# A change to a kernel

A Trainium2 kernel in raw Bass. Each change is traced through the code before it is run; then its result is given, and at the end why.

## The inputs

From the reference program:

~~~python
D_MODEL = 1024
BATCH = 1
SEQ = 256
DEPTH = 2
HEAD_DIM = 64
HEADS_PER_GROUP = 8
DILATION_GROUPS = ((128, 1), (512, 4), (2048, 16))
N_GROUPS = len(DILATION_GROUPS)
N_ATTN_HEADS = N_GROUPS * HEADS_PER_GROUP
QKV_WIDTH = N_ATTN_HEADS * HEAD_DIM
ATTN_OUT = HEADS_PER_GROUP * HEAD_DIM
CONV_WIDTH = D_MODEL
CONV_K = 3
D_FF = ((8 * D_MODEL // 3) + 127) // 128 * 128
IN_WIDTH = 3 * QKV_WIDTH + 3 * CONV_WIDTH + 2 * D_MODEL
NUM_BUCKETS = 32
MAX_DISTANCE = 2048
BLOCK = 128
N_SUB = 3
EPS = 1e-6
NEG_INF = -1e30
DEPTH_2 = 1
CHUNK = 64
N_HEADS = 16
N_KV_HEADS = 4
WINDOW = 128
WINDOW_CHUNKS = WINDOW // CHUNK
N_BUCKETS = 32
MAX_DISTANCE_2 = 128
LRU_WIDTH = D_MODEL
LRU_BLOCKS = 16
LRU_BLOCK = LRU_WIDTH // LRU_BLOCKS
CONV_WIDTH_2 = 4
LRU_C = 8.0
D_FF_2 = 2816
RMS_EPS = 1e-6
Q_W = N_HEADS * HEAD_DIM
KV_W = N_KV_HEADS * HEAD_DIM
IN_W = Q_W + 2 * KV_W + 2 * LRU_WIDTH
N_BRANCHES = 2
NEG_INF_2 = -1e30
_drawn_inputs = setup_inputs
def setup_inputs(seed=0):
    out = dict(first_inputs(seed))
    for name, value in second_inputs(seed + 1).items():
        if name != "x":
            out[name + "_2"] = value
    return out
def setup_inputs(seed=0):
    import zlib
    import numpy as np
    out = dict(_drawn_inputs(seed))
    spreads = {}
    factors = {'rg_a_b_2': 4.374, 'attn_sinks_2': 8.0, 'ffn2_post_g_2': 3.552}
    for name, (base, spread) in spreads.items():
        noise = np.random.default_rng([zlib.crc32(name.encode()), seed]).standard_normal(out[name].shape)
        drawn = base * np.exp(spread * noise) if base else spread * noise
        out[name] = __import__('jax').numpy.asarray(drawn.astype(out[name].dtype))
    for name, factor in factors.items():
        out[name] = (out[name] * factor).astype(out[name].dtype)
    return out
~~~

## The kernel

This version passes the check below. Parts that the changes do not touch are left out, as marked.

~~~python
import itertools
import math
from contextlib import ExitStack
import concourse.bass as bass
from concourse import mybir
F32 = mybir.dt.float32
F32R = mybir.dt.float32r
ALU = mybir.AluOpType
ACT = mybir.ActivationFunctionType
AX = mybir.AxisListType.X
P = 128
T = 256
D = 1024
KC = D // P
# ... lines 15 to 57 left out
def slot_tables():
    slot, prev, full, last, free = [], [], [], {}, {}
    raws = [16, 16, 16]
    for s, kind in enumerate(STAGES):
        for k in range(UNITS[kind]):
# ... lines 63 to 68 left out
            prev.append(last.get(c, -1))
            last[c] = n
# ... lines 71 to 134 left out
def build(nc, a, out):
    ctx = ExitStack()
    with ctx:
        def sb(name, shape, dt=F32, where=None):
            return (where or ctx).enter_context(nc.sbuf_tensor(name, shape, dt))
        def sem(name):
            return ctx.enter_context(nc.semaphore(name))
# ... lines 142 to 182 left out
            S = sb("S", [P, 2, 768], F32, r)
# ... lines 184 to 207 left out
        with ExitStack() as r:
            oH2 = sb("oH2", [P, KC, T], F32R, r)
            oL2 = sb("oL2", [P, KC, T], F32R, r)
# ... lines 211 to 244 left out
        def norm_tiles(A):
            return (xn_a, ub_a) if A in (1, 4, 7, 8) else (xn_b, ub_b)
        def gains(A):
            if A < 6:
                return nsc[:, :], modt[:, 0:8]
            g = V_G2 + 16 * (A - 6)
            return vec[:, g:g + 8], None
        def raw_of(n):
            w = raw[:, n % 3, :]
            if n in SWAPPED:
                return w.rearrange("p (m e f) -> p m e f", e=2, f=HD)[:, :, ::-1, :]
            return w
        def paired(n, w):
            return w.rearrange("p (m e f) -> p m e f", e=2, f=HD) if n in SWAPPED else w
        def parts_of(n):
            c = SLOT[n]
            return (hi[:, c, :], lo[:, c, :]) if c < 3 else (w3[:, 0, :], w3[:, 1, :])
        hs = f3[:, :].rearrange("p (t f) -> p t f", t=2)
        sg = f1[:, :].rearrange("p (t f) -> p t f", t=2)
        PA = ctx.enter_context(nc.psum_tensor("PA", [P, 1024], F32))
        PB = ctx.enter_context(nc.psum_tensor("PB", [P, 1024], F32))
        PC = ctx.enter_context(nc.psum_tensor("PC", [P, 2048], F32))
        prod = [PA[:, 0:512], PA[:, 512:1024], PC[:, 1536:2048]]
        both = [PA[:, :], PC[:, 0:1024], PC[:, 1024:2048]]
# ... lines 269 to 275 stand in the diff
            home = raw[:, u, :] if u < 4 else early[:, (1, 2, 4, 5)[u - 4], :]
            return home.rearrange("p (k f) -> p k f", k=KC)
        gate_hi = oH1[:, :, :].rearrange("p c t -> p (c t)")
        gate_lo = oL1[:, :, :].rearrange("p c t -> p (c t)")
        def pair(i):
            return PB if i % 2 else PA
        def turned(i):
            return pair(i)[:, :].rearrange("p (t x) -> p t x", t=2)[:, :, 0:UC].rearrange("p t (f q) -> p t f q", f=2)
        def by_tile(h):
            return h.rearrange("p f (t q) -> p t f q", t=2)
        raw_full = [sem(f"raw_full{i}") for i in range(4)]
        ada_full2 = sem("ada_full2")
        ada_in = [sem(f"ada_in{i}") for i in range(4)]
        ada_d, ada_p, ada_used = sem("ada_d"), sem("ada_p"), sem("ada_used")
        first_low = sem("first_low")
        hi_done, lo_done, unit_done = sem("hi_done"), sem("lo_done"), sem("unit_done")
        gu0_done, d_done = sem("gu0_done"), sem("d_done")
        sil_done, h32_done, hT_done = sem("sil_done"), sem("h32_done"), sem("hT_done")
        hH_done, hL_done = sem("hH_done"), sem("hL_done")
        x_in, x_done, sq_done, std_done = sem("x_in"), sem("x_done"), sem("sq_done"), sem("std_done")
        xn_done, tn_done, ua_done, ud_done = sem("xn_done"), sem("tn_done"), sem("ua_done"), sem("ud_done")
        nh_done, nl_done = sem("nh_done"), sem("nl_done")
        rs_done = sem("rs_done")
        gc_done = sem("gc_done")
        mod_done, mods_rdy = sem("mod_done"), sem("mods_rdy")
        gate_h, gate_l = sem("gate_h"), sem("gate_l")
# ... lines 302 to 308 stand in the diff
        sg_done, m32_done = sem("sg_done"), sem("m32_done")
        mH_done, mL_done = sem("mH_done"), sem("mL_done")
        c_full, c_turned = sem("c_full"), sem("c_turned")
        in_full, rel_full, ones_rdy = sem("in_full"), sem("rel_full"), sem("ones_rdy")
        const_done, rowsT, vec_done, cs_done = sem("const_done"), sem("rowsT"), sem("vec_done"), sem("cs_done")
        lines_mm, lines_sb, lines_out = sem("lines_mm"), sem("lines_sb"), sem("lines_out")
        xc_done, rg_mm, gl_done = sem("xc_done"), sem("rg_mm"), sem("gl_done")
        lru_a, lru_v = sem("lru_a"), sem("lru_v")
        wrg_zero, wrg_full, sink_full = sem("wrg_zero"), sem("wrg_full"), sem("sink_full")
        b_rdy, kq_done, ks_done, cp_done = sem("b_rdy"), sem("kq_done"), sem("ks_done"), sem("cp_done")
        lam_a, lam_v = sem("lam_a"), sem("lam_v")
        out_full = sem("out_full")
        ada_v = a["ada_w"].rearrange("l (k p) f -> l p k f", p=P)
        wg_v = a["ffn_w_gate"].rearrange("l j (k p) f -> (l j) p k f", p=P)
        wu_v = a["ffn_w_up"].rearrange("l j (k p) f -> (l j) p k f", p=P)
        wd_v = a["ffn_w_down"].rearrange("l j (i f p) d -> (l j) i p f d", p=P, f=2)
        win_v = a["w_in"].rearrange("l (k p) f -> l p k f", p=P)
        wco_v = a["w_conv_out"].rearrange("l (k p) f -> l p k f", p=P)
        wao_v = a["w_attn_out"].rearrange("l (k p) f -> l p k f", p=P)
        wo_v = a["w_o"].rearrange("l (k p) f -> l p k f", p=P)
        ffn2_v = [tuple([a[f"ffn{n}_w1_2"].rearrange("l (k p) f -> l p k f", p=P),
                         a[f"ffn{n}_w3_2"].rearrange("l (k p) f -> l p k f", p=P),
                         a[f"ffn{n}_w2_2"].rearrange("l (i f p) d -> l i p f d", p=P, f=2)])
                  for n in (1, 2)]
# ... lines 333 to 341 left out
        def tail_banks(tail, wide):
            n, out_ = 0, []
            for kind, j in tail:
                if kind == "ya" and wide:
                    out_.append(PC[:, 0:1024])
# ... lines 347 to 367 left out
        def _(sp):
# ... lines 369 to 379 left out
            def load_ada(unit):
                if unit is None:
# ... lines 382 to 468 left out
        def _(gp):
# ... lines 470 to 515 left out
            for l in range(DEPTH):
                load_gate(3 * l + 1)
                for h in range(8):
                    load_bias(h, 1, (nl_done, (3 * l + 1) * 8 + 8) if h < 2 else (lg_done, l * STEPS + 4 * (h // 2) + h % 2 - 1))
# ... lines 520 to 532 left out
            for h in range(8):
                load_bias(h, 2, (nl_done, 7 * 8 + 8) if h < 2 else (lg_done, 2 * STEPS + 2 * h - 2))
            load_gate(8)
        @block.scalar
        def _(act):
            A = nc.scalar.activation
            def split(n):
# ... lines 540 to 542 left out
                A(paired(n, parts_of(n)[0]), raw_of(n), ACT.Copy).then_inc(hi_done, 1)
# ... lines 544 to 547 left out
            def gate_high(p):
                act.wait_ge(ada_used, ada_no(p, 11) + 1)
                A(gate_hi, acc[:, 2 * D:3 * D], ACT.Copy).then_inc(gate_h, 1)
# ... lines 551 to 569 left out
            def post_of(s, t):
                return (("p", s, t), lambda h: PC[:, t * D + h * 512:t * D + (h + 1) * 512],
# ... lines 572 to 580 left out
            def apply(Aq, t, between=None):
# ... lines 582 to 588 left out
                def evict(c):
                    return A(ub[:, c, :], PC[:, t * D + c * P:t * D + (c + 1) * P], ACT.Identity,
                             scale=gain[:, c:c + 1], bias=(z8 if shift is None else shift)[:, c:c + 1])
                def high(j):
                    who, count = evicted(Aq, t, j)
                    act.wait_ge(ua_done if who == "act" else ud_done, count)
                    A(nh[:, 2 * j:2 * j + 2, t * P:(t + 1) * P], ub[:, 2 * j:2 * j + 2, :], ACT.Copy)\
# ... lines 596 to 605 left out
                if between is not None:
# ... lines 607 to 657 left out
            def ffn(s, fo):
                b = BASE[s]
                def silu(i, t):
# ... lines 661 to 664 left out
                    if s - 1 in BARE:
# ... lines 666 to 668 left out
                        A(sg[:, t, :], pair(i)[:, t * 512:t * 512 + UC], ACT.Silu, scale=rstd[:, E:E + 1])\
                            .then_inc(sil_done, 1)
                    else:
                        A(sg[:, t, :], pair(i)[:, t * 512:t * 512 + UC], ACT.Silu).then_inc(sil_done, 1)
                def hidden(i):
# ... lines 674 to 676 left out
                    A(by_tile(hid(cH, i)), turned(i), ACT.Copy).then_inc(hH_done, 2)
                def hidden_tile(i, t):
                    act.wait_ge(hT_done, (fo * NG + i) * 2 + t + 1)
                    A(by_tile(hid(cH, i))[:, t], turned(i)[:, t], ACT.Copy).then_inc(hH_done, 1)
# ... lines 681 to 699 left out
                silu(NG - 1, 1)
                A(spare[:, :], eps[:, 0:1], ACT.Sqrt)
                hidden_tile(NG - 1, 0)
                if s < 8:
                    split(b + (34 if s == 6 else 33))
                hidden_tile(NG - 1, 1)
            def weights_out(blk, st0, s):
                nb = len(parts(blk, s)) * width(blk, s) // P
                act.wait_ge(t_done, st0 + s + 1)
                if s >= 2:
                    act.wait_ge(av_done, st0 // 2 + s // 2 if blk == 1 else 16 + s - 1)
                if nb == 6 and s % 2:
                    A(weights_t(s, 4, 6), PT[:, 4 * P:6 * P], ACT.Copy)
                    nb = 4
                A(weights_t(s, 0, nb), PT[:, 0:nb * P], ACT.Copy).then_inc(pt_done, 1)
            def exps(blk, st0, s):
                act.wait_ge(lg_done, st0 + s + 1)
                if blk == 1:
                    L = S[:, s % 2, 0:3 * width(1, s)]
                    A(L, L, ACT.Exp, bias=negm[:, s % 4, 0:1], accum_out=ssum[:, s % 4, 0:1]).then_inc(ex_done, 1)
                else:
                    for e in range(2):
                        i = A(logits2(s)[:, e, :], logits2(s)[:, e, :], ACT.Exp,
                              bias=negm[:, s % 4, e:e + 1], accum_out=ssum[:, s % 4, e:e + 1])
# ... lines 724 to 730 stand in the diff
                    last = n == len(units) - 1
                    if n == 0:
                        per_chunk()
                    if last:
                        split(b + n + 3)
                    after(b + n)
                    if kind == "yc" and not last:
                        split(b + n + 3)
                    if kind in ("ga", "gc"):
                        dst = to_gate(kind, j)
                        if gbias is None:
                            A(dst[:, :], banks[n], ACT.Sigmoid).then_inc(sg_done, 1)
                        else:
                            for m in range(2):
                                c = gbias + (KC if kind == "ga" else 0) + 2 * j + m
                                i = A(dst[:, m * T:(m + 1) * T], banks[n][:, m * T:(m + 1) * T],
                                      ACT.Sigmoid, bias=vec[:, c:c + 1])
                            i.then_inc(sg_done, 1)
                    elif kind == "yc":
                        act.wait_ge(m32_done, n0 + j + 1)
                        A(mH[:, 2 * j:2 * j + 2, :].rearrange("p c t -> p (c t)"), m32[:, :], ACT.Copy)\
                            .then_inc(mH_done, 1)
                    if last:
                        split(b + n + 4)
# ... lines 755 to 803 left out
            def mixer(s, l):
                b = BASE[s]
                for n in range(6):
                    after(b + n)
                    if n % 2:
                        for t in range(2):
                            i = A(v1[:, t, n // 2 * 512:(n // 2 + 1) * 512], pair(1 - n // 2 % 2)[:, t * 512:(t + 1) * 512],
                                  ACT.Copy)
                        i.then_inc(v_done, 1)
                    split(b + n + 3)
                for n in range(12):
                    after(b + 6 + n)
                    A((k1 if n % 2 else q1)[:, n // 2 * 2:n // 2 * 2 + 2, :],
                      both[n % 3].rearrange("p (c e t) -> p c e t", c=2, e=2)[:, :, 1, :], ACT.Copy).then_inc(qa_done, 1)
# ... lines 818 to 821 left out
                def conv_high(j):
                    act.wait_ge(c32_done, l * 4 + j + 1)
                    A(cH[:, 2 * j:2 * j + 2, :].rearrange("p c t -> p (c t)"), f3[:, :], ACT.Copy)\
                        .then_inc(cH_done, 1)
                def last_chunk():
                    weights_out(1, st0, 15)
                    conv_high(3)
                    chunk_high(l * 4 + 3, 3, oH1)
                for j in range(4):
# ... lines 831 to 834 left out
                    if j:
                        chunk_high(l * 4 + j - 1, j - 1, oH1)
# ... lines 837 to 841 left out
                    A(f1[:, :], prod[0], ACT.Copy).then_inc(cv_act, 1)
# ... lines 843 to 845 left out
                    A(f2[:, :], prod[1], ACT.Copy).then_inc(cv_act, 1)
# ... lines 847 to 855 left out
                act.wait_ge(ol_done, 4 * l + 4)
# ... lines 857 to 881 left out
            A(k2[:, :, :].rearrange("p c t -> p (c t)"), prod[1], ACT.Copy).then_inc(kq_done, 1)
            split(b + 4)
            def queries(j, o):
                A(q2[:, 2 * j:2 * j + 2, :].rearrange("p c t -> p (c t)"), o, ACT.Copy, scale=HD ** -0.5)\
# ... lines 886 to 905 left out
            def lru(j, stage):
                if stage == 0:
                    act.wait_ge(lru_v, 6 * j + 1)
                    A(lt, lw, ACT.Tanh, scale=-1.0)
                    A(ra, lw, ACT.Exp).then_inc(lru_a, 1)
                elif stage == 1:
                    act.wait_ge(lru_v, 6 * j + 3)
                    A(lt, lw, ACT.Sqrt).then_inc(lru_a, 1)
                else:
                    act.wait_ge(lru_v, 6 * j + 5)
                    A(cH[:, 2 * j:2 * j + 2, :].rearrange("p c t -> p (c t)"), lw, ACT.Copy).then_inc(cH_done, 1)
            def gelu(j):
                act.wait_ge(gc_done, j + 1)
                A(gl, gl, ACT.Gelu_apprx_tanh).then_inc(gl_done, 1)
            for hu in range(2 * len(SPREAD)):
                c, u = chunk_of(hu), hu // 2 - 1
                j, i = divmod(hu - 2, 6)
                if i == 4 and 0 <= j < 4:
                    after(b + 3 + u)
                    if j:
                        act.wait_ge(lru_v, 6 * j - 1)
                    A(gl, prod[(1, 0, 1, 0)[j]], ACT.Copy).then_inc(gc_done, 1)
                m, r = divmod(hu, 3)
                if r == 0 and 1 <= m <= 8:
                    weights_out(2, 32, 2 * m - 1)
                if r < 2 and m < 8:
                    exps(2, 32, 2 * m + r)
                if r == 2 and m < 8:
                    weights_out(2, 32, 2 * m)
                if c is not None:
                    chunk_high(8 + c, c, oH2)
                if i == 5 and 0 <= j < 4:
                    gelu(j)
                if i == 3 and j >= 0:
                    recurrent_gates(j)
                if i == 3 and 1 <= j < 4:
                    lru(j - 1, 2)
                if i == 0 and j >= 1:
                    lru(j - 1, 1)
                if i == 4 and 0 <= j < 4:
                    lru(j, 0)
                if hu % 2 == 0 and u >= 0:
                    after(b + 3 + u)
                    if SPREAD[u] == "q":
                        queries(u // 3 + 1, prod[(u + 1) % 2])
                    elif SPREAD[u] in ("ga", "gc"):
                        gate2(f1 if SPREAD[u] == "ga" else f2, SPREAD[u], 0, prod[1])
                    split(b + 6 + u)
                if i == 1 and j == 4:
                    lru(j - 1, 2)
            def last_chunks():
                after(b + 16)
                gate2(f3, "ga", 1, prod[2])
                split(b + 19)
            tail(7, TAIL_AT2 + 3, TAIL2[3:], BANK2[3:], gate_home2, V_BG, mH2, m322, 8, last_chunks)
            change(7, wo_between(7), mixer_behind(8))
            ffn(8, 5)
            change(8, nothing, nothing)
        @block.vector
        def _(dve):
            V = nc.vector
            def split(n):
                dve.wait_ge(hi_done, n + 1)
                h, l = parts_of(n)
                V.tensor_tensor(paired(n, l), raw_of(n), paired(n, h.bitcast(F32)), ALU.subtract).then_inc(lo_done, 1)
            def low_part(n, half):
# ... lines 972 to 974 left out
                i = V.tensor_tensor(l[:, c], raw[:, n % 3, c], h[:, c].bitcast(F32), ALU.subtract)
# ... lines 976 to 981 left out
            def gate_low(p):
                dve.wait_ge(gate_h, p + 1)
                V.tensor_tensor(gate_lo, acc[:, 2 * D:3 * D], gate_hi.bitcast(F32), ALU.subtract).then_inc(gate_l, 1)
            def ada_unit(col, w, done):
                o = acc[:, col:col + UC]
                V.tensor_scalar(o, w[:, 0, :], cs[:, 0:1], None, ALU.mult)
                for k in range(1, KC):
                    dve.drain()
                    i = V.scalar_tensor_tensor(o, w[:, k, :], cs[:, k:k + 1], o, ALU.mult, ALU.add)
                i.then_inc(done, 1)
            def ada(unit):
                if unit is None:
# ... lines 994 to 1001 left out
            def mods(p):
                l, s = divmod(p, 3)
                dve.wait_ge(mod_done, p + 1)
                V.tensor_tensor(modt[:, :], MOD, vec[:, l * 128 + s * 24:l * 128 + s * 24 + 16], ALU.add)
                dve.drain()
                g = V_NORM + l * 24 + s * 8
                V.scalar_tensor_tensor(nsc[:, :], modt[:, 8:16], 1.0, vec[:, g:g + KC], ALU.add, ALU.mult)\
                    .then_inc(mods_rdy, 1)
                dve.drain()
            def gates_in(p):
                dve.wait_ge(gate_mm, p + 1)
                dve.wait_ge(gb_full, (p + 1) * 16)
                V.tensor_tensor(gate_b[:, 0:512], PB[:, 0:512], gate_b[:, 0:512], ALU.add)
                V.tensor_tensor(gate_b[:, 512:1024], PB[:, 512:1024], gate_b[:, 512:1024], ALU.add)\
# ... lines 1016 to 1034 left out
            def apply(Aq, t):
# ... lines 1036 to 1038 left out
                for c in range(4, KC):
                    src = PC[:, t * D + c * P:t * D + (c + 1) * P]
                    if shift is None:
                        i = V.tensor_scalar(ub[:, c, :], src, gain[:, c:c + 1], None, ALU.mult)
                    else:
                        i = V.tensor_scalar(ub[:, c, :], src, gain[:, c:c + 1], shift[:, c:c + 1], ALU.mult, ALU.add)
# ... lines 1045 to 1049 left out
            def lows(Aq, t, pairs):
                ub = norm_tiles(Aq)[1]
                for j in pairs:
                    dve.wait_ge(nh_done, Aq * 8 + t * 4 + j + 1)
                    V.tensor_tensor(nl[:, 2 * j:2 * j + 2, t * P:(t + 1) * P], ub[:, 2 * j:2 * j + 2, :],
                                    nh[:, 2 * j:2 * j + 2, t * P:(t + 1) * P].bitcast(F32), ALU.subtract)\
                        .then_inc(nl_done, 1)
            def add_gated(s, t, halves=(0, 1)):
                for h in halves:
# ... lines 1059 to 1061 left out
                    V.tensor_tensor(f1[:, :], PC[:, t * D + h * 512:t * D + (h + 1) * 512],
                                    gate_b[:, h * 512:(h + 1) * 512], ALU.mult)
                    dve.drain()
                    V.scalar_tensor_tensor(xh, f1[:, :], 1.0 if STAGES[s] == "mix1" else 0.5, xh,
                                           ALU.mult, ALU.add).then_inc(x_done, 1)
# ... lines 1067 to 1074 left out
            def post_gained(s, t):
                if t == 0:
                    dve.wait_ge(gb_full, (s + 1) * 16)
                for h, f in enumerate((f1, f3)):
                    dve.wait_ge(sq_done, squared(s, t, h))
                    V.tensor_tensor(f[:, :], PC[:, t * D + h * 512:t * D + (h + 1) * 512],
                                    gate_b[:, h * 512:(h + 1) * 512], ALU.mult)
            def post_added(s, t, between=None):
                rs = recip(("p", s, t))
                for h, f in enumerate((f1, f3)):
                    xh = x[:, t, h * 512:(h + 1) * 512]
                    V.scalar_tensor_tensor(xh, f[:, :], rs, xh, ALU.mult, ALU.add).then_inc(x_done, 1)
                    if h == 0 and between is not None:
# ... lines 1088 to 1153 left out
            def ffn(s, fo, first=None):
                b = BASE[s]
                mid, end = ffn_ada(s)
                def mult(i, t):
                    dve.wait_ge(sil_done, (fo * NG + i) * 2 + t + 1)
                    gate, value = sg[:, t, :], pair(i)[:, t * 512 + UC:(t + 1) * 512]
# ... lines 1160 to 1165 left out
                def low(i):
                    dve.wait_ge(hH_done, (fo * NG + i) * 2 + 2)
                    V.tensor_tensor(by_tile(hid(cL, i)), turned(i), by_tile(hid(cH, i)).bitcast(F32), ALU.subtract)\
                        .then_inc(hL_done, 2)
                def low_tile(i, t):
                    dve.wait_ge(hH_done, (fo * NG + i) * 2 + t + 1)
                    V.tensor_tensor(by_tile(hid(cL, i))[:, t], turned(i)[:, t], by_tile(hid(cH, i))[:, t].bitcast(F32),
                                    ALU.subtract).then_inc(hL_done, 1)
# ... lines 1174 to 1178 left out
                if first is not None:
                    first()
                for i in range(1, NG - 1):
                    if i > 1 or first is None:
# ... lines 1183 to 1188 left out
                    if i == 1 and first is not None:
# ... lines 1190 to 1195 left out
                    ada(end[i])
                    split(b + 3 * i + 4)
                    if i == 5 and s < 6:
                        gate_low(s)
                ada(mid[NG - 1])
                if s == 6:
                    split(b + 32)
                low(NG - 2)
                split(b + (33 if s == 6 else 32))
                mult(NG - 1, 0)
                mult(NG - 1, 1)
                low_tile(NG - 1, 0)
                return lambda: low_tile(NG - 1, 1)
            def logits(blk, st0, s, buse):
                w = width(blk, s)
                h = head1(s) if blk == 1 else s // 2
                dve.wait_ge(sc_done, st0 + s + 1)
                if tile_at(blk, s) == 0 and blk == 1:
                    dve.wait_ge(b_full[h % 2], (buse + h // 2 + 1) * 16)
                elif tile_at(blk, s) == 0:
                    dve.wait_ge(b_rdy, 3 * h + 3)
                if s >= 2:
                    dve.wait_ge(t_done, st0 + s - 1)
                if blk == 1:
# ... lines 1220 to 1232 stand in the diff
                w = width(blk, s)
                dve.wait_ge(ex_done, st0 + s + 1)
                if blk == 1:
                    V.reciprocal(rinv[:, 0:1], ssum[:, s % 4, 0:1])
                    dve.drain()
                    L = S[:, s % 2, 0:3 * w]
                    V.tensor_scalar(L, L, rinv[:, 0:1], None, ALU.mult).then_inc(nm_done, 1)
                else:
                    V.reciprocal(rinv[:, :], ssum[:, s % 4, :])
                    dve.drain()
                    for e in range(2):
                        L = logits2(s)[:, e, 0:w]
                        i = V.tensor_scalar(L, L, rinv[:, e:e + 1], None, ALU.mult)
# ... lines 1246 to 1252 stand in the diff
                b = BASE[s] + at
                for n, (kind, j) in enumerate(units):
                    if ada_ is not None and n in TAIL_ADA:
                        ada((ada_, 5 + TAIL_ADA.index(n)))
                    if n == 0:
                        per_chunk()
                    after(b + n)
                    if kind in ("ga", "gc"):
                        sgn = sgn + 1
                    elif kind == "ya":
                        dve.wait_ge(sg_done, sgn)
                        if wide:
                            for e in range(2):
                                V.tensor_tensor(ya[:, e * 512:(e + 1) * 512], banks[n][:, e * 512:(e + 1) * 512],
                                                to_gate("ga", e)[:, :], ALU.mult)
                        else:
                            V.tensor_tensor(ya[:, :], banks[n], to_gate("ga", j)[:, :], ALU.mult)
                    else:
                        dve.wait_ge(sg_done, sgn)
                        V.tensor_tensor(m32[:, :], banks[n], to_gate("gc", j)[:, :], ALU.mult)
                        dve.drain()
                        e = (j % 2) if wide else 0
                        V.tensor_tensor(m32[:, :], m32[:, :], ya[:, e * 512:(e + 1) * 512], ALU.add)\
# ... lines 1276 to 1278 left out
                        V.tensor_tensor(mL[:, 2 * j:2 * j + 2, :].rearrange("p c t -> p (c t)"), m32[:, :],
                                        mH[:, 2 * j:2 * j + 2, :].rearrange("p c t -> p (c t)").bitcast(F32),
                                        ALU.subtract).then_inc(mL_done, 1)
# ... lines 1282 to 1307 left out
            def small_terms():
                dve.wait_ge(lines_mm, 1)
                for g in range(4):
                    V.tensor_copy(lines[0:(16 if g == 3 else 8), g, :], PC[0:(16 if g == 3 else 8), g * 512:g * 512 + 384])
                dve.drain().then_inc(lines_sb, 1)
                dve.wait_ge(lam_a, 4)
                V.tensor_scalar(lamk[:, 4, :], lamk[:, 1, :], 1.0, None, ALU.add)
                dve.drain()
                V.tensor_scalar(lamk[:, 5, :], lamk[:, 4, :], -1.0, None, ALU.add)
                dve.drain()
                V.tensor_tensor(lamk[:, 5, :], lamk[:, 1, :], lamk[:, 5, :], ALU.subtract)
# ... lines 1319 to 1321 left out
                V.tensor_tensor(lamk[:, 2, :], lamk[:, 2, :], lamk[:, 3, :], ALU.add)
                dve.drain()
                V.tensor_tensor(lamk[:, 2, :], lamk[:, 2, :], lamk[:, 5, :], ALU.add)
# ... lines 1325 to 1327 left out
            def mixer(s, l):
                b = BASE[s]
                V.tensor_copy(cwl[:, :], vec[:, l * 24 + V_CONV:l * 24 + V_CONV + 24])
                for n in range(18):
                    if n == 12:
                        gates_in(s)
                    if n >= 6:
                        dve.wait_ge(qa_done, l * 12 + n - 5)
                        o = (k1 if n % 2 else q1)[:, (n - 6) // 2 * 2:(n - 6) // 2 * 2 + 2, :]
                        V.tensor_tensor(o, both[n % 3].rearrange("p (c e t) -> p c e t", c=2, e=2)[:, :, 0, :], o,
                                        ALU.add).then_inc(qk_done, 1)
# ... lines 1339 to 1344 left out
                def conv(j, taps):
                    for tap in taps:
# ... lines 1347 to 1352 left out
                        for m in range(2):
                            V.scalar_tensor_tensor(f3[:, m * T:(m + 1) * T], cpad[:, m, 2 + tap:2 + tap + T],
                                                   cwl[:, tap * 8 + 2 * j + m:tap * 8 + 2 * j + m + 1],
                                                   f3[:, m * T:(m + 1) * T], ALU.mult, ALU.add)
# ... lines 1357 to 1359 left out
                def conv_low(j):
                    dve.wait_ge(cH_done, l * 4 + j + 1)
                    V.tensor_tensor(cL[:, 2 * j:2 * j + 2, :].rearrange("p c t -> p (c t)"), f3[:, :],
                                    cH[:, 2 * j:2 * j + 2, :].rearrange("p c t -> p (c t)").bitcast(F32),
                                    ALU.subtract)
                def last_chunk():
                    conv(3, (0, 1, 2))
                    conv_low(3)
                    chunk_low(l * 4 + 3, 3, oH1, oL1)
                for j in range(4):
# ... lines 1370 to 1374 left out
                    if j:
                        chunk_low(l * 4 + j - 1, j - 1, oH1, oL1)
# ... lines 1377 to 1433 left out
            def lru(j, stage):
                if stage == 0:
                    dve.wait_ge(lru_a, 3 * j + 1)
                    for m in range(2):
                        i = V.tensor_scalar(lw[:, m * T:(m + 1) * T], ra[:, m * T:(m + 1) * T],
                                            lamk[:, 0, 2 * j + m:2 * j + m + 1], None, ALU.mult)
                    i.then_inc(lru_v, 1)
                    V.tensor_tensor(ig, ig, xc, ALU.mult).then_inc(lru_v, 1)
                elif stage == 1:
                    dve.wait_ge(lru_a, 3 * j + 2)
                    V.tensor_tensor(lw, ra, ra, ALU.mult)
                    dve.drain()
                    V.scalar_tensor_tensor(lw, lw, 1.0, lt, ALU.add, ALU.mult).then_inc(lru_v, 1)
                elif stage == 2:
                    dve.wait_ge(lru_a, 3 * j + 3)
                    V.tensor_tensor(lt, lt, ig, ALU.mult).then_inc(lru_v, 1)
                    dve.drain()
                    for m in range(2):
                        V.tensor_tensor_scan(lw[:, m * T:(m + 1) * T], ra[:, m * T:(m + 1) * T],
                                             lt[:, m * T:(m + 1) * T], 0.0, ALU.mult, ALU.add)
                    dve.drain()
                    dve.wait_ge(gl_done, j + 1)
                    V.tensor_tensor(lw, lw, gl, ALU.mult).then_inc(lru_v, 1)
                else:
                    dve.wait_ge(cH_done, 8 + j + 1)
                    V.tensor_tensor(cL[:, 2 * j:2 * j + 2, :].rearrange("p c t -> p (c t)"), lw,
                                    cH[:, 2 * j:2 * j + 2, :].rearrange("p c t -> p (c t)").bitcast(F32),
                                    ALU.subtract).then_inc(lru_v, 1)
            def conv2(j, c):
                after(b + 3 + 3 * j)
                V.tensor_copy(cpad[:, :, 4:], prod[1 - j % 2].rearrange("p (c t) -> p c t", c=2)).then_inc(cp_done, 1)
                if c is not None:
                    chunk_low(8 + c, c, oH2, oL2)
                dve.drain()
                for m in range(2):
                    c = 2 * j + m
                    V.tensor_scalar(xc[:, m * T:(m + 1) * T], cpad[:, m, 1:1 + T],
                                    vec[:, V_CONV2 + c:V_CONV2 + c + 1], vec[:, V_CONVB2 + c:V_CONVB2 + c + 1],
                                    ALU.mult, ALU.add)
                taps2(j, (1,))
            def taps2(j, taps):
                for tap in taps:
                    dve.drain()
                    for m in range(2):
                        c = V_CONV2 + 8 * tap + 2 * j + m
                        i = V.scalar_tensor_tensor(xc[:, m * T:(m + 1) * T], cpad[:, m, 1 + tap:1 + tap + T],
                                                   vec[:, c:c + 1], xc[:, m * T:(m + 1) * T], ALU.mult, ALU.add)
                if taps[-1] == 3:
                    i.then_inc(xc_done, 1)
            for hu in range(2 * len(SPREAD)):
                c, u = chunk_of(hu), (hu - 3) // 2
                j, i = divmod(hu - 2, 6)
                m, r = divmod(hu, 3)
                if r and m < 8:
                    normalise(2, 32, 2 * m + r - 1)
                if r < 2 and m < 8:
                    logits(2, 32, 2 * m + r, 8)
                if i == 0 and 0 <= j < 4:
                    conv2(j, c)
                if i == 1 and 0 <= j < 4:
                    taps2(j, (2, 3))
                if i == 4 and 1 <= j < 4:
                    lru(j - 1, 3)
                    dve.drain()
                if i == 4 and 0 <= j < 4:
                    lru(j, 0)
                if i == 5 and 0 <= j < 4:
                    lru(j, 1)
                if i == 2 and 1 <= j < 4 or i == 1 and j == 4:
                    lru(j - 1, 2)
                if i == 0 and j == 4 and c is not None:
                    chunk_low(8 + c, c, oH2, oL2)
                if hu % 2 == 1 and u >= 0:
                    split(b + 6 + u)
                if i == 3 and c is not None:
                    chunk_low(8 + c, c, oH2, oL2)
            def last_chunks():
                lru(3, 3)
                split(b + 19)
            tail(7, TAIL_AT2 + 3, TAIL2[3:], BANK2[3:], gate_home2, mH2, mL2, m322, ya2, False, 8, 19, last_chunks,
                 None)
            wo_change(7, lambda: split(BASE[8] + 2))
            ffn_change(8, ffn(8, 5), nothing)
        @block.tensor
        def _(pe):
            MM = nc.tensor.matmul
            def arrive(n):
                pe.wait_ge(lo_done, n + 1)
            def mm3(o, n, c0, w, xh, xl, first, last):
                wh, wl = parts_of(n)
                MM(o, wh[:, c0:c0 + w], xl, start=first, stop=False, skip_group_check=True)
                MM(o, wl[:, c0:c0 + w], xh, start=False, stop=False, skip_group_check=True)
                return MM(o, wh[:, c0:c0 + w], xh, start=False, stop=last, skip_group_check=True)
            def tok3(o, n, c0, w, xh, xl, first, last):
                wh, wl = parts_of(n)
                MM(o, xl, wh[:, c0:c0 + w], start=first, stop=False, skip_group_check=True)
                MM(o, xh, wl[:, c0:c0 + w], start=False, stop=False, skip_group_check=True)
                return MM(o, xh, wh[:, c0:c0 + w], start=False, stop=last, skip_group_check=True)
            def need(Aq, t, k):
                pe.wait_ge(nl_done, Aq * 8 + t * 4 + k // 2 + 1)
            def tile_of(v, k, t):
                return v[:, k, t * P:(t + 1) * P]
# ... lines 1536 to 1556 left out
            def wide(n, o, kh, t, first, last, Aq=None, mid=None):
# ... lines 1558 to 1562 left out
                for e in range(2):
                    if halves and e:
                        arrive(n)
                    for kk in (0, 1) if e == 0 else (2, 3):
                        k = 4 * kh + kk
                        if Aq is not None:
                            need(Aq, t, k)
                        i = tok3(o, n, kk * 512, 512, tile_of(nh, k, t), tile_of(nl, k, t),
                                 first and kk == 0, last and kk == 3)
                    if e == 0 and mid is not None:
# ... lines 1573 to 1588 left out
            def turn_x(Aq, t):
                bare = Aq - 1 in BARE
                src = x[:, t, :] if bare else norm_tiles(Aq)[0]
                for h in range(2):
# ... lines 1593 to 1596 left out
                    for c in range(4 * h, 4 * h + 4):
                        i = nc.tensor.transpose(PC[:, t * D + c * P:t * D + (c + 1) * P], src[:, c * P:(c + 1) * P],
                                                ident[:, :])
                    i.then_inc(tn_done, 1)
            def ffn(s, fo, first=None):
                b = BASE[s]
                def up(i, kh, t, Aq=None, mid=None):
                    n = b + up_unit(i, kh)
                    m = wide(n, pair(i)[:, t * 512:(t + 1) * 512], kh, t, kh == 0, kh == 1, Aq, mid)
# ... lines 1606 to 1614 left out
                def down(i, t, h):
# ... lines 1616 to 1618 left out
                    for f in range(2):
                        m = tok3(PC[:, t * D + h * 512:t * D + (h + 1) * 512], n, f * D + h * 512, 512,
# ... lines 1621 to 1629 left out
                if first is not None:
                    first()
                for i in range(1, NG):
# ... lines 1633 to 1640 left out
                    if i < NG - 1:
                        if i == 6 and s < 6:
                            pe.wait_ge(hL_done, (fo * NG + i - 1) * 2 + 2)
                            gate_sums(s)
                        if i == 1 and first is not None:
                            pe.wait_ge(lines_sb, 1)
                        for t in range(1 if i == NG - 2 and s != 6 else 2):
                            for h in range(2):
                                down(i - 1, t, h)
                i = NG - 1
                down(i - 1, 0, 0)
                turn_h(i, 0)
                down(i - 1, 0, 1)
                down(i, 0, 0)
                down(i, 0, 1)
                turn_h(i, 1)
                for n in range(2 if s == 6 else 0, 4):
                    down(i - 2 + n // 2, 1, n % 2)
                    if s < 5:
                        mods(s + 1, n)
                if s < 6:
                    turn_x(s + 1, 0)
                down(i, 1, 0)
                down(i, 1, 1)
                if s == 6:
                    turn_x(s + 1, 0)
# ... lines 1667 to 1673 stand in the diff
                    i = MM(SC[:, c0:c0 + w], qt[p0:p0 + HD, qc, t * P:(t + 1) * P], kt[p0:p0 + HD, kc, 0:w],
                           start=True, stop=True, skip_group_check=True)
                i.then_inc(sc_done, 1)
            def turn_weights(blk, st0, s):
                pe.wait_ge(nm_done, st0 + s + 1)
                if s >= 1:
                    pe.wait_ge(pt_done, st0 + s)
                w = width(blk, s)
                nb = w // P
                for b in range(len(parts(blk, s)) * nb):
# ... lines 1684 to 1711 stand in the diff
                    if n == 0:
                        first_unit(k, banks[n])
                    elif kind in ("ga", "gc"):
                        unit(k, banks[n], nh, nl)
                    elif kind == "ya":
                        pe.wait_ge(ol_done, taken)
                        unit(k, banks[n], oH, oL, nk=nka, cw=512 if wide_ else UC)
                    elif j == 0 and first_yc is not None:
                        first_yc(k, banks[n])
                    else:
                        unit(k, banks[n], cH, cL)
            def out_proj(s, mH, mL, n0):
                b = BASE[s] + UNITS[STAGES[s]] - 4
                def part(j, t):
                    arrive(b + j)
                    pe.wait_ge(mL_done, n0 + j + 1)
                    for h in range(2):
                        for kk in range(2):
                            m = tok3(PC[:, t * D + h * 512:t * D + (h + 1) * 512], b + j, kk * D + h * 512, 512,
                                     tile_of(mH, 2 * j + kk, t), tile_of(mL, 2 * j + kk, t),
                                     j == 0 and kk == 0, j == 3 and kk == 1)
                        if j == 3 and (t, h) != (1, 1):
                            m.then_inc(d_done, 1)
                    if t:
# ... lines 1736 to 1779 left out
            def bias_lines():
                pe.wait_ge(rel_full, 4 * 16)
                for n, g in enumerate(SLOTS):
                    MM(PC[0:8, n * 512:n * 512 + 384], relt1[:, g * 8:(g + 1) * 8], oneh1[:, g * 384:(g + 1) * 384],
                       start=True, stop=True)
                MM(PC[0:16, 1536:1920], relt2[:, :], oneh2[:, :], start=True, stop=True).then_inc(lines_mm, 1)
            def mixer(s, l):
                b = BASE[s]
                def value(n, t, Aq=None, mid=None):
                    m = wide(b + n, pair(1 - n // 2 % 2)[:, t * 512:(t + 1) * 512], n % 2, t, n % 2 == 0, n % 2 == 1,
# ... lines 1790 to 1911 left out
            def first_unit(k, o):
                pe.wait_ge(ol_done, 16)
                unit(k, o, oH2, oL2)
# ... lines 1915 to 1923 left out
            tail(7, TAIL_AT2 + 3, TAIL2[3:], BANK2[3:], oH2, oL2, False, first_unit, KC, 16, first_recurrent)
# ... lines 1925 to 1960 left out
~~~

## The check

Each version is built for the chip and then run in the instruction-level simulator with its race detector on. The run must end, and the outputs must be finite and agree with the reference within bounds. A version can fail by a data race, a semaphore race, a deadlock, NaN or inf, wrong values, a read of memory that it has not written, or a refusal by the build. The simulator fills memory that was never written with NaN and refuses most reads of bytes that still belong to an earlier tile. The race detector takes semaphore waits and drains, with what follows from them, as order. Queue order serves between TensorE's matmuls and transposes, except in the row-tile case below; on another engine it does not order a compute instruction's write after an earlier compute instruction's read, whatever the distance. It also counts as data races, when nothing orders them, two engines on one PSUM bank and 32-partition quadrant, reads included; two matmuls from different row tiles of one tiling mode into one bank and quadrant; and two Pool instructions in which different Q7 cores both read or both write the same 16 partitions, the cores being counted from each operand's start partition. A wait on an engine's compute instruction covers its earlier compute instructions. Most reads of SBUF or PSUM bytes last written under another tensor's name are refused, padding included.

## Change 1, to the kernel above

~~~diff
--- before.py
+++ after.py
@@ -269,7 +269,7 @@
         MOD = PB[:, 512:528]
         SC = PC[:, 0:1024]
         PT = PB[:, 0:768]
-        OB = PC[:, 1024:1280]
+        OB = [PC[:, 1024:1280], PC[:, 1280:1536]]
         RA = PB[:, 512:1024]
         RX = PC[:, 1536:2048]
         def first_ada(u):
@@ -302,7 +302,8 @@
         gb_full, gate_mm, gate_rdy, fin_full = sem("gb_full"), sem("gate_mm"), sem("gate_rdy"), sem("fin_full")
         v_done, qa_done, qk_done = sem("v_done"), sem("qa_done"), sem("qk_done")
         b_full = [sem(f"b_full{i}") for i in range(2)]
-        sc_done, lg_done, ex_done, t_done = sem("sc_done"), sem("lg_done"), sem("ex_done"), sem("t_done")
+        sc_done, sc_free = sem("sc_done"), sem("sc_free")
+        lg_done, ex_done, t_done = sem("lg_done"), sem("ex_done"), sem("t_done")
         nm_done, pt_done, av_done = sem("nm_done"), sem("pt_done"), sem("av_done")
         oh_done, ol_done = sem("oh_done"), sem("ol_done")
         cv_act, c32_done, cH_done = sem("cv_act"), sem("c32_done"), sem("cH_done")
@@ -724,7 +725,7 @@
                     i.then_inc(ex_done, 1)
             def chunk_high(n, c, oH):
                 act.wait_ge(av_done, 2 * n + 2)
-                A(oH[:, c, :], OB, ACT.Copy).then_inc(oh_done, 1)
+                A(oH[:, c, :], OB[c % 2], ACT.Copy).then_inc(oh_done, 1)
             def tail(s, at, units, banks, to_gate, gbias, mH, m32, n0, per_chunk):
                 b = BASE[s] + at
                 for n, (kind, j) in enumerate(units):
@@ -1220,13 +1221,14 @@
                     L = S[:, s % 2, 0:3 * w].rearrange("p (g n) -> p g n", g=3)
                     b = B[:, h % 2, :].rearrange("p (g n) -> p g n", g=3)
                     V.scalar_tensor_tensor(L, SC[:, 0:768].rearrange("p (g n) -> p g n", g=3)[:, :, 0:w], HD ** -0.5,
-                                           b[:, :, ::-1] if w == 256 else b[:, :, 127::-1], ALU.mult, ALU.add)
+                                           b[:, :, ::-1] if w == 256 else b[:, :, 127::-1], ALU.mult, ALU.add)\
+                        .then_inc(sc_free, 1)
                     dve.drain()
                     V.reduce_max(negm[:, s % 4, 0:1], S[:, s % 2, 0:3 * w], AX, negate=True).then_inc(lg_done, 1)
                 else:
                     b = B2[:, h % 2]
                     V.tensor_tensor(logits2(s), SC.rearrange("p (g n) -> p g n", g=2)[:, :, 256 - w:257],
-                                    b[:, :, ::-1] if w == 256 else b[:, :, w::-1], ALU.add)
+                                    b[:, :, ::-1] if w == 256 else b[:, :, w::-1], ALU.add).then_inc(sc_free, 1)
                     dve.drain()
                     V.reduce_max(negm[:, s % 4, :], logits2(s), AX, negate=True).then_inc(lg_done, 1)
             def normalise(blk, st0, s):
@@ -1246,7 +1248,7 @@
                     i.then_inc(nm_done, 1)
             def chunk_low(n, c, oH, oL):
                 dve.wait_ge(oh_done, n + 1)
-                V.tensor_tensor(oL[:, c, :], OB, oH[:, c, :].bitcast(F32), ALU.subtract)\
+                V.tensor_tensor(oL[:, c, :], OB[c % 2], oH[:, c, :].bitcast(F32), ALU.subtract)\
                     .then_inc(ol_done, 1)
             def tail(s, at, units, banks, to_gate, mH, mL, m32, ya, wide, n0, sg0, per_chunk, ada_):
                 sgn = sg0
@@ -1667,7 +1669,7 @@
             def logits(blk, st0, s):
                 w, t, ps = width(blk, s), tile_at(blk, s), parts(blk, s)
                 if s >= 1:
-                    pe.wait_ge(lg_done, st0 + s)
+                    pe.wait_ge(sc_free, st0 + s)
                 for g in SLOTS if blk == 1 else range(2):
                     qt, qc, p0, kt, kc, _ = ps[g]
                     c0 = g * 256 if blk == 1 else g * 512 + 256 - w
@@ -1684,28 +1686,28 @@
                     c0 = b * P if blk == 1 else b // nb * (w + 1) + b % nb * P
                     i = nc.tensor.transpose(PT[:, b * P:(b + 1) * P], S[:, s % 2, c0:c0 + P], ident[:, :])
                 i.then_inc(t_done, 1)
-            def attend(t, groups, last):
-                o = OB[:, t * P:(t + 1) * P]
+            def attend(c, t, groups, last):
+                o = OB[c % 2][:, t * P:(t + 1) * P]
                 for n, blocks in enumerate(zip(*groups)):
                     for e, (v, p) in enumerate(blocks):
                         i = MM(o[e * HD:(e + 1) * HD, :], v, p, start=n == 0, stop=n == last, skip_group_check=True)
                 i.then_inc(av_done, 1)
             def attend1(st0, l, pair):
                 pe.wait_ge(pt_done, st0 + 2 * pair + 2)
-                if pair % 2 == 0 and pair:
-                    pe.wait_ge(ol_done, l * 4 + pair // 2)
+                if pair % 2 == 0 and pair >= 4:
+                    pe.wait_ge(ol_done, l * 4 + pair // 2 - 1)
                 nb = 1 + pair % 2
                 groups = [[(v1[:, kb, part[5]:part[5] + HD], weights_block(e, g * nb + kb))
                            for g, part in enumerate(parts(1, 2 * pair + e)) for kb in range(nb)] for e in range(2)]
-                attend(pair % 2, groups, 3 * nb - 1)
+                attend(pair // 2, pair % 2, groups, 3 * nb - 1)
             def attend2(s):
                 pe.wait_ge(pt_done, 32 + s + 1)
-                if s % 2 == 0 and s:
-                    pe.wait_ge(ol_done, 8 + s // 2)
+                if s % 2 == 0 and s >= 4:
+                    pe.wait_ge(ol_done, 8 + s // 2 - 1)
                 nb = 1 + s % 2
                 groups = [[(v2[:, kb, part[5]:part[5] + HD], weights_block(s, e * nb + kb))
                            for kb in range(nb)] for e, part in enumerate(parts(2, s))]
-                attend(s % 2, groups, nb - 1)
+                attend(s // 2, s % 2, groups, nb - 1)
             def tail(s, at, units, banks, oH, oL, wide_, first_unit, nka, taken, first_yc=None):
                 for n, (kind, j) in enumerate(units):
                     k = BASE[s] + at + n
~~~

### Trace

**Step 1. The diff in order.**
- `OB` changes from one slice, `PC[:, 1024:1280]`, to a list of two, `PC[:, 1024:1280]` and `PC[:, 1280:1536]`.
- A semaphore `sc_free` is added beside `sc_done`.
- ACT `chunk_high` reads `OB[c % 2]`.
- DVE `logits`, both blocks: the instruction that reads `SC` increments `sc_free`. `lg_done` stays on `reduce_max`.
- DVE `chunk_low` reads `OB[c % 2]`.
- PE `logits` waits on `sc_free` in place of `lg_done`, at the same count `st0 + s`.
- PE `attend` takes the chunk number and writes `OB[c % 2]`.
- `attend1` and `attend2` now wait on `ol_done` only from index 4, at one chunk less. Callers pass `pair // 2` and `s // 2`.

**Step 2. Does `sc_free` count correctly?** One increment comes per DVE `logits` call, on exactly one instruction in each branch. With `st0` at 32 for block 2 and 16 steps per block, the value before step s is `st0 + s` once step s-1 has read `SC`, the same count that `lg_done` had. One engine makes all the printed increments, so only one set can meet each wait. The count closes.

**Step 3. Does PE need anything else that `lg_done` covered?** PE `logits` writes `SC` = `PC[:, 0:1024]`, banks 0 and 1 of `PC`. After the `sc_free` instruction, DVE runs `reduce_max` on `S` or `logits2(s)`, which the block-1 lines show as SBUF (`S = sb("S", ...)`). PE writes no SBUF. The increment is on the reading instruction itself, so it fires on completion. In block 2 that reader covers both groups of `SC` in one instruction. The earlier release is sound for `SC`.

**Step 4. Where do the two `OB` slices lie?** `PC` is `[P, 2048]` fp32, that is 8192 bytes per partition, or four banks of 512 columns. Columns 1024 to 1535 are exactly the third bank. `OB[0]` takes its first half and `OB[1]` its second half. The slices have disjoint bytes but share one bank on all 128 partitions. The Trainium skill (PSUM page) states that two engines on the same bank and quadrant at once collide, even at disjoint columns, reads included. The check counts this as a data race.

So the question is whether a PE write of one chunk can be unordered with the ACT or DVE read of the previous chunk.

**Step 5. What the waits now give.** For `attend2`:
- s = 0: no `ol_done` wait, chunk 0, `OB[0]`.
- s = 1: none, chunk 0.
- s = 2: 2 >= 4 is false, so none. Chunk 1, `OB[1]`. Before the change it waited for `ol_done` 9, chunk 0's DVE read.
- s = 4: waits for `8 + 2 - 1` = 9, so chunk 0 is consumed. Chunk 2, `OB[0]`. Chunk 1's reads are not covered.
- s = 14: waits for 14, which is chunk 5. Chunk 6's reads are not covered.

For bytes this is right: chunk c overwrites the half last used by chunk c-2, and its wait is for c-2. For the bank it leaves chunk c-1 open. The remaining printed wait in `attend2` is `pt_done` at `32 + s + 1`.

**Step 6. Could `pt_done` cover the ACT read of chunk c-1?** A wait on ACT's `pt_done` covers earlier ACT instructions, so the order on ACT decides. `chunk_of` is left out, but its trips can be bounded. DVE calls `chunk_low` only at i = 0 or i = 3, with `j, i = divmod(hu - 2, 6)`, so hu is 2, 5, 8, ..., 26, the last through `j == 4`. At hu = 2 chunk 0 cannot be due: `chunk_high(8, 0, oH2)` waits for `av_done` 18, which needs `attend2(1)`, which needs `weights_out(2, 32, 1)`, and ACT issues that at hu = 3. Eight chunks in order then occupy hu = 5, 8, ..., 26, that is chunk c at 3c + 5.

ACT at hu = 5: m = 1, r = 2. The body reaches `if r == 2 and m < 8: weights_out(2, 32, 2 * m)` first, which is step 2, and only afterwards `chunk_high(8 + c, c, oH2)` for c = 0. So the `pt_done` increment to 35 precedes the read of `OB[0]`, and `attend2(2)` waits for exactly 35. That wait says nothing about the later `chunk_high`.

Middle trip, c = 3: hu = 14, m = 4, `weights_out` step 8 and then `chunk_high` of chunk 3. `attend2(8)` waits for `pt_done` 41, already given, and `ol_done` 11, chunk 2. Chunk 3's read is open. At c = 6, hu = 23, step 14 and chunk 6 stand the same way.

**Step 7. Could another wait on PE order it by accident?** Between `attend2(1)` and `attend2(2)`, PE may run `turn_weights(3)` or `logits`. `turn_weights(3)` needs `nm_done` 36, from `normalise` of step 3 at DVE hu = 5, which stands above `chunk_low` in that trip. It does not cover the read. `logits(4)` needs `sc_free` 36, from DVE's step 3 at hu = 4, also earlier.

A wait reaching DVE past hu = 5, such as `logits(5)` on `sc_free` 37, would order it only if PE issued that before `attend2(2)`. The PE schedule of block 2 is left out. ACT's `weights_out` of step 4 at hu = 8 waits for `av_done` 19, which is `attend2(2)`, so PE cannot let that step trail by much.

On the printed lines, `attend2(2)` writes the bank while ACT's copy of `OB[0]`, and then DVE's `chunk_low` subtraction, may read it.

**Step 8. Block 1.** `attend1` pair 2 loses its wait in the same way, and pair 4 waits for `l * 4 + 1`, chunk 0, not chunk 1. ACT's lines around `chunk_high(l * 4 + j - 1, ...)` are partly left out, so where the copy falls against `weights_out` of step 5 is not visible. The same bank is shared there, and block 1 may meet the fault earlier in the run.

**Step 9. Do the `start=True` flags hurt the other half?** The skill's zero region is the whole bank on the written quadrants, bits only. Each `attend` finishes its groups before the next begins, and the two heads use 64-partition halves. Data of the finished chunk stays, so no wrong values come from the flags.

**Step 10. Deadlock or unwritten data?** Waits only became weaker or earlier, so no new cycle appears. `OB[1]` is written by `attend` under tensor `PC` before `chunk_high` waits for its `av_done`. Both close.

**Step 11. Weighing.** The `sc_free` half is sound. The double buffer separates bytes but not banks, and the removed `ol_done` order was what kept PE off the bank while ACT and DVE read it. The forecast is a PSUM bank conflict reported as a data race. Only order given by left-out lines in both blocks could spare it.

Verdict before the run: it fails with a data race (chance of passing: 5 in 100).

### Result

The version failed with a data race.

~~~text
PsumBankConflict: PSUM bank conflict (core 0): PE WRITE(PC) and the earlier Activation READ(PC) both use PSUM bank 6, partitions 0-31, and nothing orders them: the earlier instruction is Activation instruction #909 and engine PE is only synchronized with Activation instructions through #908.
Prior Instruction I-3203 : ACT Activation wait:S[av_done]>=18 out=[dt.float32r@oH2_set:[[2048, 128], [1, 256]]] in=[dt.float32@PC_set+1024:[[2048, 128], [1, 256]], 0, 1, 0] func=ActivationFunctionType.Copy  update:S[oh_done]++1
Current Instruction I-17682 :  PE Matmult wait:S[pt_done]>=35 out=[dt.float32@PC_set+1280:[[2048, 64], [1, 128]]] in=[dt.float32@pT_set:[[1280, 128], [1, 128]], dt.float32@v2_set:[[512, 128], [1, 64]]] start_tensor_calc=True stop_tensor_calc=True tile_size=(128, 64) tile_position=(0, 0) 
~~~

## Trying a fix

Steps 4 to 6 found it: `attend2(2)`, the matmul waiting for `pt_done` 35, writes `OB[1]` at `PC` +1280 while the ACT copy after `av_done` 18 reads +1024, both in bank 6. The one-chunk-late `ol_done` waits did it; step 8's `attend1` gets the same mend.

~~~diff
--- before.py
+++ after.py
@@ -1695,6 +1695,6 @@
             def attend1(st0, l, pair):
                 pe.wait_ge(pt_done, st0 + 2 * pair + 2)
-                if pair % 2 == 0 and pair >= 4:
-                    pe.wait_ge(ol_done, l * 4 + pair // 2 - 1)
+                if pair % 2 == 0 and pair:
+                    pe.wait_ge(ol_done, l * 4 + pair // 2)
                 nb = 1 + pair % 2
                 groups = [[(v1[:, kb, part[5]:part[5] + HD], weights_block(e, g * nb + kb))
@@ -1703,6 +1703,6 @@
             def attend2(s):
                 pe.wait_ge(pt_done, 32 + s + 1)
-                if s % 2 == 0 and s >= 4:
-                    pe.wait_ge(ol_done, 8 + s // 2 - 1)
+                if s % 2 == 0 and s:
+                    pe.wait_ge(ol_done, 8 + s // 2)
                 nb = 1 + s % 2
                 groups = [[(v2[:, kb, part[5]:part[5] + HD], weights_block(s, e * nb + kb))
~~~

Before chunk c is written, `ol_done` now covers DVE's read of chunk c-1, and through `oh_done` ACT's read too. `attend2(2)` waits for 9 again. These waits stood in the passing kernel, so a new deadlock is unlikely. The early `SC` release and the alternating halves remain, though the halves no longer overlap in time. The remaining risk is a fault hidden later in the run, in a left-out use of columns 1280 to 1535 or around `sc_free`. Chance of passing: 91 in 100.

The patched version passed the check.

The pass confirms that the two restored `ol_done` waits remove the conflict in the simulator; the patched version was not run on a chip. It cures the fault and gives up the overlap of writing one `OB` half while the other is read; the `sc_free` release stays. The block-1 hunk was not tested alone.

## Why change 1 failed

Accesses of two engines to PSUM must be kept apart by bank and 32-partition quadrant, whatever the columns: the rule stands in the Trainium skill's PSUM page and in the check. Before the change, `ol_done` at one count per finished chunk kept PE off the bank. That increment comes from `chunk_low`, which itself waits for `oh_done`, so both reads were covered. By that page, accesses that overlap on a chip raise `PSUM_COLLISION`, and colliding readers mostly get wrong data.

The trace in hindsight. Steps 4 to 6 decided it, and they hold.

Step 6 inferred the order from printed calls because `chunk_of` is left out; #908 and #909 agree with it. Step 7's doubt about an unseen PE wait is settled for `attend2(2)`: PE was synchronized only through #908. Step 8 rested on left-out lines; the report names block 2. The patched version restores `ol_done` in both blocks, so its pass does not settle whether block 1 conflicted without it. It keeps `sc_free` in both blocks and passes, which agrees with steps 2 and 3 in the simulator.

To carry over. When a PSUM buffer is split in two and the writer's wait on its readers is moved back one use, check that the halves lie in different banks or quadrants, not only in different columns. If they share both a bank and a quadrant, check that the writer's remaining waits cover the read of the other half on every reading engine; a signal from an instruction that stands before the read does not cover it.
